# Second-norm input stage: merged output-row loads, a three-deep PSUM ring in the last layer, and filler matmuls to keep the tensor engine clocked up

A Trainium2 kernel in raw Bass, reviewed for correctness before it was run.

## The reference

~~~python
import jax, jax.numpy as jnp
from jax import lax
import numpy as np
D_MODEL = 1024
BATCH = 1
SEQ = 1024
DEPTH = 2
DEC_BATCH = 8
DEC_SEQ = 1
PAST_LEN = 4096
PAGE_SIZE = 128
HEAD_DIM = 64
N_Q_HEADS = 8
N_KV_HEADS = 2
Q_PER_KV = N_Q_HEADS // N_KV_HEADS
ATTN_DIM = N_Q_HEADS * HEAD_DIM
KV_DIM = N_KV_HEADS * HEAD_DIM
CONV_GROUPS = 8
CONV_DIM = CONV_GROUPS * HEAD_DIM
MIX_DIM = ATTN_DIM + CONV_DIM
IN_DIM = ATTN_DIM + 2 * KV_DIM + 3 * CONV_DIM
WINDOW = 128
ATTN_BLOCK = 128
CONV_K = 3
ROPE_THETA = 10000.0
N_GROUPS = 4
EXPERTS_PER_GROUP = 8
N_EXPERTS = N_GROUPS * EXPERTS_PER_GROUP
TOP_K = 2
D_EXPERT = 512
MOE_BLOCK = 256
LN_EPS = 1e-5
DEEPNORM_ALPHA = (2 * DEPTH) ** 0.25
DEEPNORM_BETA = (8 * DEPTH) ** -0.25
kernel_name = 'hymba_swa_sinkconv_hmoe_step'
def layer_norm(x, g, b):
    xf = x.astype(jnp.float32)
    mu = xf.mean(-1, keepdims=True)
    var = jnp.square(xf - mu).mean(-1, keepdims=True)
    return ((xf - mu) * lax.rsqrt(var + LN_EPS) * g + b).astype(x.dtype)
def rope(x, pos):
    half = HEAD_DIM // 2
    inv = ROPE_THETA ** (-jnp.arange(half, dtype=jnp.float32) / half)
    ang = pos.astype(jnp.float32)[:, None] * inv[None, :]
    cos = jnp.cos(ang)[:, None, :]
    sin = jnp.sin(ang)[:, None, :]
    x1 = x[..., :half].astype(jnp.float32)
    x2 = x[..., half:].astype(jnp.float32)
    return jnp.concatenate([x1 * cos - x2 * sin, x2 * cos + x1 * sin], -1).astype(x.dtype)
def in_projection(x, w_in, pos):
    bsz, n = x.shape[:2]
    z = x @ w_in
    cuts = [ATTN_DIM, ATTN_DIM + KV_DIM, ATTN_DIM + 2 * KV_DIM,
            ATTN_DIM + 2 * KV_DIM + CONV_DIM, ATTN_DIM + 2 * KV_DIM + 2 * CONV_DIM]
    q, k, v, gate_b, gate_c, h = jnp.split(z, cuts, axis=-1)
    q = rope(q.reshape(bsz, n, N_Q_HEADS, HEAD_DIM), pos)
    k = rope(k.reshape(bsz, n, N_KV_HEADS, HEAD_DIM), pos)
    v = v.reshape(bsz, n, N_KV_HEADS, HEAD_DIM)
    return q, k, v, gate_b, gate_c * h
def sink_attention(q, k, v, mask, sinks):
    bsz, nb, nq = q.shape[:3]
    qg = q.reshape(bsz, nb, nq, N_KV_HEADS, Q_PER_KV, HEAD_DIM)
    s = jnp.einsum('bnqkgd,bnskd->bnkgqs', qg, k,
                   preferred_element_type=jnp.float32) * (HEAD_DIM ** -0.5)
    s = jnp.where(mask[None, :, None, None], s, -jnp.inf)
    sink = sinks.astype(jnp.float32).reshape(1, 1, N_KV_HEADS, Q_PER_KV, 1, 1)
    m = jnp.maximum(s.max(-1, keepdims=True), sink)
    p = jnp.exp(s - m)
    p = p / (p.sum(-1, keepdims=True) + jnp.exp(sink - m))
    o = jnp.einsum('bnkgqs,bnskd->bnqkgd', p.astype(v.dtype), v)
    return o.reshape(bsz, nb * nq, ATTN_DIM)
def window_attention_prompt(q, k, v, sinks):
    bsz, n = q.shape[:2]
    nb = n // ATTN_BLOCK
    qb = q.reshape(bsz, nb, ATTN_BLOCK, N_Q_HEADS, HEAD_DIM)
    def band(t):
        tb = t.reshape(bsz, nb, ATTN_BLOCK, N_KV_HEADS, HEAD_DIM)
        prev = jnp.pad(tb[:, :-1], ((0, 0), (1, 0), (0, 0), (0, 0), (0, 0)))
        return jnp.concatenate([prev, tb], axis=2)
    blk = jnp.arange(nb)[:, None, None]
    qpos = blk * ATTN_BLOCK + jnp.arange(ATTN_BLOCK)[None, :, None]
    kpos = (blk - 1) * ATTN_BLOCK + jnp.arange(2 * ATTN_BLOCK)[None, None, :]
    d = qpos - kpos
    mask = (kpos >= 0) & (d >= 0) & (d <= WINDOW)
    return sink_attention(qb, band(k), band(v), mask, sinks)
def causal_conv(u_ext, w):
    n = u_ext.shape[1] - (CONV_K - 1)
    return sum(u_ext[:, j:j + n] * w[j] for j in range(CONV_K))
def mixer_prompt(x, w_in, w_o, sinks, conv_w):
    n = x.shape[1]
    pos = jnp.arange(n)
    q, k, v, gate_b, u = in_projection(x, w_in, pos)
    a = window_attention_prompt(q, k, v, sinks)
    c = causal_conv(jnp.pad(u, ((0, 0), (CONV_K - 1, 0), (0, 0))), conv_w)
    mix = jnp.concatenate([a, gate_b * c], -1) @ w_o
    buf = min(WINDOW, n)
    return mix, k[:, -buf:], v[:, -buf:], u[:, -(CONV_K - 1):]
def mixer_sample(x, k_cache, v_cache, conv_state, w_in, w_o, sinks, conv_w):
    n = x.shape[1]
    pos = PAST_LEN + jnp.arange(n)
    q, k, v, gate_b, u = in_projection(x, w_in, pos)
    buf = k_cache.shape[1]
    kk = jnp.concatenate([k_cache, k], 1)
    vv = jnp.concatenate([v_cache, v], 1)
    kpos = PAST_LEN - buf + jnp.arange(buf + n)
    d = pos[:, None] - kpos[None, :]
    mask = ((d >= 0) & (d <= WINDOW))[None]
    a = sink_attention(q[:, None], kk[:, None], vv[:, None], mask, sinks)
    u_ext = jnp.concatenate([conv_state, u], 1)
    c = causal_conv(u_ext, conv_w)
    mix = jnp.concatenate([a, gate_b * c], -1) @ w_o
    return mix, kk[:, -buf:], vv[:, -buf:], u_ext[:, -(CONV_K - 1):]
def hier_moe(x, w_rg, b_rg, w_re, b_re, w_gate, w_up, w_down):
    bsz, n, dm = x.shape
    x2 = x.reshape(bsz * n, dm)
    t = x2.shape[0]
    g_prob = jax.nn.softmax((x2 @ w_rg + b_rg).astype(jnp.float32), -1)
    grp = jnp.argmax(g_prob, -1)
    p_grp = jnp.take_along_axis(g_prob, grp[:, None], -1)
    e_logits = (x2 @ w_re + b_re).astype(jnp.float32).reshape(t, N_GROUPS, EXPERTS_PER_GROUP)
    e_logits = jnp.take_along_axis(e_logits, grp[:, None, None], 1)[:, 0]
    top_p, top_i = lax.top_k(jax.nn.softmax(e_logits, -1), TOP_K)
    gate = p_grp * top_p / top_p.sum(-1, keepdims=True)
    expert = grp[:, None] * EXPERTS_PER_GROUP + top_i
    a_n = t * TOP_K
    flat_e = expert.reshape(a_n)
    flat_tok = jnp.arange(a_n) // TOP_K
    order = jnp.argsort(flat_e)
    se = flat_e[order]
    counts = jnp.bincount(flat_e, length=N_EXPERTS)
    blk = max(8, min(MOE_BLOCK, a_n // N_EXPERTS))
    n_blocks = -(-a_n // blk) + N_EXPERTS
    padded = (counts + blk - 1) // blk * blk
    pad_end = jnp.cumsum(padded)
    pad_start = pad_end - padded
    start = jnp.cumsum(counts) - counts
    dest = pad_start[se] + jnp.arange(a_n) - start[se]
    xs = jnp.zeros((n_blocks * blk, dm), x2.dtype).at[dest].set(x2[flat_tok[order]])
    block_e = jnp.minimum(jnp.searchsorted(pad_end, jnp.arange(n_blocks) * blk, side='right'),
                          N_EXPERTS - 1)
    def expert_mlp(args):
        xb, e = args
        h = jax.nn.silu(xb @ w_gate[e]) * (xb @ w_up[e])
        return h @ w_down[e]
    ys = lax.map(expert_mlp, (xs.reshape(n_blocks, blk, dm), block_e)).reshape(n_blocks * blk, dm)
    y_sorted = ys[dest] * gate.reshape(a_n)[order][:, None].astype(x2.dtype)
    y = jnp.zeros((t, dm), x2.dtype).at[flat_tok[order]].add(y_sorted)
    return y.reshape(bsz, n, dm)
def setup_inputs(seed: int = 0) -> dict:
    key = jax.random.key(seed)
    ks = jax.random.split(key, 20)
    def nrm(k, shape, scale):
        return jax.random.normal(k, shape, jnp.float32) * scale
    buf = min(WINDOW, PAST_LEN)
    return {
        'x_prompt': nrm(ks[0], (BATCH, SEQ, D_MODEL), 1.0),
        'x_sample': nrm(ks[1], (DEC_BATCH, DEC_SEQ, D_MODEL), 1.0),
        'cache_k_win': nrm(ks[2], (DEPTH, DEC_BATCH, buf, N_KV_HEADS, HEAD_DIM), 1.0),
        'cache_v_win': nrm(ks[3], (DEPTH, DEC_BATCH, buf, N_KV_HEADS, HEAD_DIM), 1.0),
        'state_conv': nrm(ks[4], (DEPTH, DEC_BATCH, CONV_K - 1, CONV_DIM), 1.0),
        'w_in': nrm(ks[5], (DEPTH, D_MODEL, IN_DIM), D_MODEL ** -0.5),
        'w_o': nrm(ks[6], (DEPTH, MIX_DIM, D_MODEL), MIX_DIM ** -0.5 * DEEPNORM_BETA),
        'attn_sinks': nrm(ks[7], (DEPTH, N_Q_HEADS), 0.5),
        'conv_w': nrm(ks[8], (DEPTH, CONV_K, CONV_DIM), CONV_K ** -0.5),
        'ln1_g': 1.0 + nrm(ks[9], (DEPTH, D_MODEL), 0.02),
        'ln1_b': nrm(ks[10], (DEPTH, D_MODEL), 0.02),
        'w_router_group': nrm(ks[11], (DEPTH, D_MODEL, N_GROUPS), D_MODEL ** -0.5),
        'b_router_group': nrm(ks[12], (DEPTH, N_GROUPS), 0.01),
        'w_router_expert': nrm(ks[13], (DEPTH, D_MODEL, N_EXPERTS), D_MODEL ** -0.5),
        'b_router_expert': nrm(ks[14], (DEPTH, N_EXPERTS), 0.01),
        'w_gate': nrm(ks[15], (DEPTH, N_EXPERTS, D_MODEL, D_EXPERT), D_MODEL ** -0.5),
        'w_up': nrm(ks[16], (DEPTH, N_EXPERTS, D_MODEL, D_EXPERT), D_MODEL ** -0.5),
        'w_down': nrm(ks[17], (DEPTH, N_EXPERTS, D_EXPERT, D_MODEL), D_EXPERT ** -0.5 * DEEPNORM_BETA),
        'ln2_g': 1.0 + nrm(ks[18], (DEPTH, D_MODEL), 0.02),
        'ln2_b': nrm(ks[19], (DEPTH, D_MODEL), 0.02),
    }
def reference(x_prompt, x_sample, cache_k_win, cache_v_win, state_conv,
              w_in, w_o, attn_sinks, conv_w, ln1_g, ln1_b,
              w_router_group, b_router_group, w_router_expert, b_router_expert,
              w_gate, w_up, w_down, ln2_g, ln2_b):
    xp, xs = x_prompt, x_sample
    kp, vp, cp, ks_, vs_, cs_ = [], [], [], [], [], []
    for l in range(DEPTH):
        moe_w = (w_router_group[l], b_router_group[l], w_router_expert[l], b_router_expert[l],
                 w_gate[l], w_up[l], w_down[l])
        mix, k_buf, v_buf, c_buf = mixer_prompt(xp, w_in[l], w_o[l], attn_sinks[l], conv_w[l])
        xp = layer_norm(DEEPNORM_ALPHA * xp + mix, ln1_g[l], ln1_b[l])
        xp = layer_norm(DEEPNORM_ALPHA * xp + hier_moe(xp, *moe_w), ln2_g[l], ln2_b[l])
        kp.append(k_buf)
        vp.append(v_buf)
        cp.append(c_buf)
        mix, k_buf, v_buf, c_buf = mixer_sample(xs, cache_k_win[l], cache_v_win[l], state_conv[l],
                                                w_in[l], w_o[l], attn_sinks[l], conv_w[l])
        xs = layer_norm(DEEPNORM_ALPHA * xs + mix, ln1_g[l], ln1_b[l])
        xs = layer_norm(DEEPNORM_ALPHA * xs + hier_moe(xs, *moe_w), ln2_g[l], ln2_b[l])
        ks_.append(k_buf)
        vs_.append(v_buf)
        cs_.append(c_buf)
    return (xp, xs, jnp.stack(kp), jnp.stack(vp), jnp.stack(cp),
            jnp.stack(ks_), jnp.stack(vs_), jnp.stack(cs_))
_drawn_inputs = setup_inputs
def setup_inputs(seed=0):
    import zlib
    import numpy as np
    out = dict(_drawn_inputs(seed))
    spreads = {}
    factors = {'attn_sinks': 42.527, 'b_router_expert': 16.948, 'b_router_group': 8.0}
    for name, (base, spread) in spreads.items():
        noise = np.random.default_rng([zlib.crc32(name.encode()), seed]).standard_normal(out[name].shape)
        drawn = base * np.exp(spread * noise) if base else spread * noise
        out[name] = __import__('jax').numpy.asarray(drawn.astype(out[name].dtype))
    for name, factor in factors.items():
        out[name] = (out[name] * factor).astype(out[name].dtype)
    return out
~~~

## The kernel before

This version passed the check below.

Parts that the change does not touch are left out, as marked.

~~~python
from contextlib import ExitStack, contextmanager
import numpy as np
import concourse.bass as bass
from concourse import mybir
F32 = mybir.dt.float32
I32 = mybir.dt.int32
ALU = mybir.AluOpType
ACT = mybir.ActivationFunctionType
AX = mybir.AxisListType
P = 128
DM = 1024
KD = DM // P
DEPTH = 2
SEQ = 1024
NS = 8
T = SEQ + NS
NB = SEQ // P
NT = NB + 1
HD, NH, NKV = 64, 8, 2
QPK = NH // NKV
NG, NE_G = 4, 8
NE = NG * NE_G
DE = 512
FD = DE // P
NR = NG + NE
CG = 4
NTILE = 6 + 3 * CG
CH = T // 3
NCH = 3
OVER = 22
FIRST = 2
WIDE = 18
NPAIR = NE - WIDE
NMID = FIRST + NPAIR
TAIL = NE - 6
TURNS3 = ((NE + 2) // 3, (NE + 1) // 3, NE // 3)
HALF = P // 2
QUART = P // 4
MID = HALF + QUART
FULL = FIRST + 2
EARLY_PAIRS = 6
NBLK = NE + OVER
ALPHA = (2 * DEPTH) ** 0.25
EPS = 1e-5
EPS2 = EPS / ALPHA ** 2
OVER_STEPS = 28
BIG = 1e30
BASE = 2
NONE = 4096
EARLY = NT - 2
PAST = 4096
SUMMED = 5
def rows_in(l, t):
    return 16 + (64 if t < SUMMED else 16) * l
def settle(eng, passed):
    eng.sem_inc(passed, 1)
class Steps:
    def __init__(self, eng, sem, passed=None):
        self.eng, self.sem, self.base, self.n, self.passed = eng, sem, 0, 0, passed
    def mark(self, ins):
        ins.then_inc(self.sem, 1)
        self.n += 1
    def wait(self):
        self.eng.wait_ge(self.sem, self.base + self.n)
        if self.passed is not None:
            settle(self.eng, self.passed)
    def link(self, ins):
        self.mark(ins)
        self.wait()
    @contextmanager
    def loop(self, count, per):
        base, n = self.base, self.n
# ... lines 73 to 79 left out
def build(nc, a):
    ctx = ExitStack()
    with ctx:
        def sb(name, shape, dt=F32):
            return ctx.enter_context(nc.sbuf_tensor(name, shape, dt))
        def sem(name):
            return ctx.enter_context(nc.semaphore(name))
        def ds(i, n):
            return bass.ds(i, n)
        rows_of = a["ytok"].rearrange("k t d -> (k t) d")
        ident = sb("ident", [P, P])
        ones = sb("ones", [P, P])
        both = sb("both", [P, HALF])
        both8 = sb("both8", [2 * NS, NS])
        upper = sb("upper", [P, P])
        iota = sb("iota", [P, P])
        masks = sb("masks", [P, 3, 2 * P])
        cosT = sb("cosT", [P, T])
        sinT = sb("sinT", [P, T])
# ... lines 99 to 102 left out
        half_mask = sb("half_mask", [64, 2])
        sinks = sb("sinks", [P, DEPTH * NH])
        sinkc = sb("sinkc", [64, DEPTH])
        convw = sb("convw", [P, DEPTH, CG, 3])
        wr = sb("wr", [P, DEPTH, KD, NR])
        br = sb("br", [P, DEPTH, NR])
        lnp = sb("lnp", [P, 4, DM])
        mhalf = sb("mhalf", [P, 1])
# ... lines 111 to 186 left out
        L = at(3456, NT, NE)
# ... lines 188 to 191 left out
        M = ws(0, NT, NE)
# ... lines 193 to 230 left out
        ROTATED = FIRST3 + [(c, ch) for c in (3, 4) for ch in range(NCH)]
        TURNED_WITH = {(1, 0): 3, (2, 0): 4, (0, 1): 5, (1, 1): 6, (2, 1): 7, (0, 2): 8}
        ps = ctx.enter_context(nc.psum_tensor("ps", [P, 8, 512], F32))
# ... lines 234 to 250 left out
        N_CONST = 17
        block = ctx.enter_context(nc.Block())
        SIGNALS = {
# ... lines 254 to 278 left out
        def _(sp):
# ... lines 280 to 293 left out
            def x_tile(t):
                sp.dma_start(xin[t][0:tile_rows(t)], a["x_all"][t * P:t * P + tile_rows(t), :]
                             ).then_inc(s[f"l2_in{t}"], 16)
            def w_tile(c, slot, done):
                sp.wait_ge(s["proj_mm"], BASE + done)
                settle(sp, s["sp_passed"])
                sp.dma_start(wring[:, slot], a["w_in"][c]).then_inc(s[f"w_in{slot}"], 16)
            sp.dma_start(ident[:], a["c_ident"]).then_inc(s["ident_in"], 16)
            for t in range(3):
                x_tile(t)
# ... lines 304 to 310 left out
            for l in range(DEPTH):
# ... lines 312 to 354 left out
                sp.dma_start(a["o_vs"][l, :, P - 1, :], vnew).then_inc(s["small_out"], 16)
                sp.dma_start(a["o_kp"][l], zT[:, 0, SEQ - P:SEQ]).then_inc(s["small_out"], 16)
                sp.dma_start(a["o_vp"][l], zT[:, 5, SEQ - P:SEQ]).then_inc(s["small_out"], 16)
                sp.wait_ge(s["copied"], BASE + 16)
                sp.wait_ge(s["conv_done"], BASE + (l + 1) * CG)
# ... lines 360 to 394 left out
                def ranked_expert(n):
# ... lines 396 to 398 left out
                    else:
                        col = (FULL, WIDE)[n % 2] + pair - (1 if pair <= EARLY_PAIRS else 2)
                    return sp.value_load(order[0:1, col:col + 1], min_val=0, max_val=NE - 1)
                sp.wait_ge(s["order_ready"], BASE + l + 1)
                settle(sp, s["sp_passed"])
# ... lines 404 to 410 left out
                down_in(NE - 1, 1, ranked_expert(NE - 1))
                if l < DEPTH - 1:
                    sp.wait_ge(s["dn_mm"], BASE + NE * (l + 1) - 1 + 2)
                    for slot in range(3):
# ... lines 415 to 424 left out
                        e = sp.value_load(over[0:1, ds(o, 1)], min_val=0, max_val=NE - 1)
                        for dst, w in ((wg[2], "w_gate"), (wu[2], "w_up")):
                            sp.dma_start(dst, a[w][l, e].rearrange("(p k) f -> p k f", p=P)
                                         ).then_inc(s["ov_w"], 16)
                        sp.dma_start(wd[0], a["w_down"][l, e].rearrange("(p k) f -> p k f", p=P)
                                     ).then_inc(s["ov_w"], 16)
                with sp.Else():
                    sp.sem_inc(s["ov_w"], 48 * OVER)
                sp.wait_ge(s["ov_out"], BASE + OVER * (l + 1))
                settle(sp, s["sp_passed"])
                sp.wait_ge(s["sc_out0"], 16 * (NE // 2) * (l + 1))
                sp.wait_ge(s["sc_out1"], 16 * (NE // 2) * (l + 1))
                settle(sp, s["sp_passed"])
                def first_in(t):
                    sp.dma_start(xin[t][0:tile_rows(t)], rows_of[t * P:t * P + tile_rows(t), :]
                                 ).then_inc(s[f"l2_in{t}"], 16)
                def both_in(t):
                    if t == NB:
                        for k in range(2):
                            sp.dma_start(both_s[k * NS:(k + 1) * NS], a["ytok"][k, SEQ:T, :]
                                         ).then_inc(s[f"l2_in{t}"], 16)
                        return
                    for tile, r0 in ((xin[t], t * P), (second[t], t * P + HALF)):
                        for k in range(2):
                            sp.dma_start(tile[k * HALF:(k + 1) * HALF], a["ytok"][k, r0:r0 + HALF, :]
                                         ).then_inc(s[f"l2_in{t}"], 16)
                if l < DEPTH - 1:
                    for t in range(SUMMED):
                        both_in(t)
                        if 0 < t < SUMMED:
                            first_in(SUMMED + t - 1)
                else:
                    for t in range(NT):
                        both_in(t)
                for t in range(NT):
                    sp.wait_ge(s["x2_ready"], BASE + NT * (l + 1) + t + 1)
                    settle(sp, s["sp_passed"])
                    sp.dma_start(a["y_all"][l + 1, t * P:t * P + tile_rows(t), :], xin[t][0:tile_rows(t)]
                                 ).then_inc(s["x2_out"], 16)
                sp.wait_ge(s["x2_out"], BASE + 16 * NT * (l + 1))
                settle(sp, s["sp_passed"])
        @block.tensor
        def _(pe):
            raise_to_base(pe, "tensor")
            mm = nc.tensor.matmul
            tr = nc.tensor.transpose
            pe.sem_inc(s["proj_mm"], 6)
            pe.sem_inc(s["wo_mm"], 2)
            pe.sem_inc(s["gu_mm"], 6)
            pe.sem_inc(s["dn_mm"], 2)
            pe.sem_inc(s["xg_mm"], 2)
            pe.wait_ge(s["ident_in"], BASE + 16)
            settle(pe, s["pe_passed"])
            def outputs_summed(l, t):
                ring = 4 if l == DEPTH - 1 else 2
                pe.wait_ge(s[f"l2_in{t}"], BASE + rows_in(l, t) + (64 if t < NB else 32))
                if t >= ring:
                    pe.wait_ge(s["l2_used"], BASE + NT * l + t - ring + 1)
                settle(pe, s["pe_passed"])
                for h in range(2):
                    bank, cols = 2 * (t % ring) + h, slice(h * 512, (h + 1) * 512)
                    if t == NB:
                        last = mm(ps[0:NS, bank, :], both8[:], both_s[:, cols], start=True, stop=True)
                    else:
                        mm(ps[0:HALF, bank, :], both[:], xin[t][:, cols], start=True, stop=True)
                        last = mm(ps[HALF:P, bank, :], both[:], second[t][:, cols], start=True, stop=True)
                last.then_inc(s["l2_mm"], 1)
            for l in range(DEPTH):
                def x_turned(t):
                    rows = P if t < NB else NS
                    bank = 4 + 2 * (t % 2) if l == 0 else 4
                    pe.wait_ge(s["x2_ready"], BASE + NT * l + t + 1)
                    pe.wait_ge(s["xt_a"], BASE + NT * l + t + (1 if l == 0 else 2))
                    if rows < P:
                        settle(pe, s["pe_passed"])
                    for k in range(KD):
                        last = tr(ps[:, bank + k // 4, (k % 4) * P:(k % 4) * P + rows],
                                  xin[t][0:rows, k * P:(k + 1) * P], ident[0:rows, 0:rows])
                    last.then_inc(s["xt_mm"], 1)
                def first_project(c, ch, needs):
                    i = NCH * ch + c
                    pe.wait_ge(s[f"w_in{c}"], BASE + 16 * (6 * l + 1))
                    bank = c if l == 0 else 6 + i % 2
                    pe.wait_ge(s["act_ev"], BASE + NTILE * NCH * l + 6 + max(i - (2 if l == 0 else 1), 0))
                    pe.wait_ge(s["xt_a"], BASE + NT * l + 2 + needs)
                    for k in range(KD):
                        last = mm(ps[:, bank, 0:CH], wring[:, c, k * P:(k + 1) * P],
                                  xT[:, k, ch * CH:(ch + 1) * CH], start=(k == 0), stop=(k == KD - 1))
                    last.then_inc(s["proj_mm"], 1)
                for t in range(3):
                    if l > 0:
                        outputs_summed(l - 1, t + 2)
                    x_turned(t)
                for c, ch in FIRST3:
                    if (c, ch) in TURNED_WITH:
                        x_turned(TURNED_WITH[c, ch])
                    first_project(c, ch, (3, 6, 9)[ch])
                pe.wait_ge(s["const_in"], BASE + 16 * N_CONST)
                pe.wait_ge(s["init"], BASE + 5)
                def project(c, slot, half, turn):
                    pe.wait_ge(s[f"w_in{slot}"], BASE + 16 * (6 * l + turn + 1))
                    for ch in range(NCH):
                        pe.wait_ge(s["act_ev"], BASE + (l * NTILE + c) * NCH + ch + 1)
                        for k in range(KD):
                            last = mm(ps[:, 3 * half + ch, 0:CH], wring[:, slot, k * P:(k + 1) * P],
                                      xT[:, k, ch * CH:(ch + 1) * CH], start=(k == 0), stop=(k == KD - 1))
                        last.then_inc(s["proj_mm"], 1)
                for c in range(3, 6):
                    project(c, c % 3, c % 2, c // 3)
                def sample_scores():
                    pe.wait_ge(s["smp_q"], BASE + l + 1)
# ... lines 536 to 540 left out
                def sample_probs():
                    pe.wait_ge(s["smp_p"], BASE + l + 1)
                    settle(pe, s["pe_passed"])
                    tr(ps[:, 7, 0:64], ssn[:, 0:P], ident[0:64, 0:64])
                    mm(ps[0:NS, 7, 64:128], sel8[:], diag, start=True, stop=True)
                    tr(ps[0:NS, 7, 128:256], zT[:, 5, SEQ:T], ident[:]).then_inc(s["smp_t"], 1)
                def sample_values():
                    pe.wait_ge(s["smp_pt"], BASE + l + 1)
                    for b in range(NS):
                        mm(ps[0:64, 7, 256:384], ptz[:, b * 64:(b + 1) * 64], vS[:, b, :], start=(b == 0), stop=False)
                    mm(ps[0:64, 7, 256:384], pnew, vnew, start=False, stop=True).then_inc(s["smp_o"], 1)
                def sample_turned():
                    pe.wait_ge(s["smp_sel"], BASE + l + 1)
                    settle(pe, s["pe_passed"])
                    tr(ps[0:64, 7, 384:448], osel, ident[0:64, 0:64]).then_inc(s["smp_ot"], 1)
                def first_values_transposed():
                    pe.wait_ge(s["smp_mix"], BASE + l + 1)
                    tr(ps[:, 6, 0:P], zT[:, 5, 0:P], ident[:]).then_inc(s["v_t"], 1)
                def first_scores(h):
                    pe.wait_ge(s["v_ev"], BASE + NB * l + 1)
                    pe.wait_ge(s["rope_done"], BASE + 15 * (l + 1))
                    pe.wait_ge(s["ot_half"], BASE + l + h)
                    for j in range(QPK):
                        last = mm(ps[:, 6 + j // 2, (j % 2) * 256:(j % 2) * 256 + 256],
                                  zT[h * HD:(h + 1) * HD, 1 + j, 0:P], zT[h * HD:(h + 1) * HD, 0, 0:2 * P],
                                  start=True, stop=True)
                    last.then_inc(s["s_mm"], 1)
                def first_probs_transposed(h):
                    pe.wait_ge(s["p_norm"], BASE + 2 * NB * l + h + 1)
                    for j in range(QPK):
                        for w in range(2):
                            last = tr(ps[:, 6 + j // 2, (j % 2) * 256 + w * P:(j % 2) * 256 + (w + 1) * P],
                                      sS0[:, j, w * P:(w + 1) * P], ident[:])
                    last.then_inc(s["pt_mm"], 1)
                def first_weighted_values(h):
# ... lines 576 to 595 left out
                def values_transposed(b, routed):
                    pe.wait_ge(s["lg_ev"], BASE + NT * l + routed)
                    tr(ps[:, 4, 0:P], zT[:, 5, block(b)], ident[:]).then_inc(s["v_t"], 1)
                def scores(b):
                    pe.wait_ge(s["pt_ev"], BASE + 2 * (NB * l + b))
# ... lines 601 to 669 left out
                def sample_x1_transposed():
# ... lines 671 to 673 left out
                    for k in range(KD):
                        last = tr(ps[:, 4, 192 + k * NS:192 + (k + 1) * NS], x1[0:NS, 0, k * P:(k + 1) * P],
                                  ident[0:NS, 0:NS])
                    last.then_inc(s["x1t_mm"], 2)
                def x1_transposed(pos, slot, rows):
# ... lines 679 to 682 left out
                    for k in range(KD):
                        last = tr(ps[:, 6 + k // 4, (k % 4) * P:(k % 4) * P + rows],
                                  x1[0:rows, slot, k * P:(k + 1) * P], ident[0:rows, 0:rows])
                        if k % 4 == 3:
                            last.then_inc(s["x1t_mm"], 1)
# ... lines 688 to 715 left out
                        out_project(b, P)
                        probs_transposed(b)
                        route(b - 1, P, b + 1)
                        weighted_values(b)
                x1_transposed(7, 1, P)
                def ranks_within(part, bank, tiles):
                    pe.wait_ge(s["rk_m"], BASE + 2 * l + part + 1)
                    n = (tiles.stop - tiles.start) * NE
                    mm(ps[:, bank, 0:n], upper[:], M[:, tiles].rearrange("p t e -> p (t e)"), start=True, stop=False)
                    mm(ps[:, bank, 0:n], ones[:], before[:, tiles].rearrange("p t e -> p (t e)"), start=False, stop=True
                       ).then_inc(s["rk_c"], 1)
                def placed(part, tiles):
                    pe.wait_ge(s["rk_r"], BASE + 2 * l + part + 1)
                    for k in range(2):
                        for t in range(tiles.start, tiles.stop):
                            last = mm(ps[:, 1, 0:2 * NE], slot_of[:, k, t], block_of[:, k, t].rearrange("p q e -> p (q e)"),
                                      start=(part == 0 and k == 0 and t == 0), stop=(part == 1 and k == 1 and t == NT - 1))
                    last.then_inc(s["rk_inv"], 1)
                def keep_busy(n):
                    for _ in range(n):
                        mm(ps[:, 5, 0:256], ident[:], masks[:, 0, :], start=True, stop=True)
                early, late = slice(0, EARLY), slice(EARLY, NT)
                out_project(8, P, ((11, lambda: ranks_within(0, 0, early)),))
                route(7, P, NB)
                placed(0, early)
                keep_busy(5)
                x1_transposed(8, 0, P)
                keep_busy(2)
                route(8, P, NB)
                keep_busy(11)
                ranks_within(1, 2, late)
                pe.wait_ge(s["rk_total"], BASE + l + 1)
                mm(ps[:, 3, 0:NE], ones[:], total[:, 0], start=True, stop=True)
                mm(ps[0:64, 3, NE:NE + 1], total.rearrange("p a e -> p (a e)"), ones[:, 0:1], start=True, stop=True
                   ).then_inc(s["rk_count"], 1)
                placed(1, late)
                pe.wait_ge(s["rk_perm"], BASE + l + 1)
                settle(pe, s["pe_passed"])
                mm(ps[0:1, 3, 64:64 + NE], cols64[0:NE, 2:3], perm[0:NE, 0:NE], start=True, stop=True)
                mm(ps[:, 3, 96:96 + NE], ones[0:NE], dplace, start=True, stop=True).then_inc(s["rk_order"], 1)
                pe.wait_ge(s["rk_found"], BASE + l + 1)
                settle(pe, s["pe_passed"])
                tr(ps[0:64, 2, 128:256], found, ident[:]).then_inc(s["rk_turned"], 1)
                pe.wait_ge(s["rk_foundT"], BASE + l + 1)
                settle(pe, s["pe_passed"])
                mm(ps[:, 2, 256:320], foundT, perm, start=True, stop=True).then_inc(s["rk_ranked"], 1)
                keep_busy(7)
                pe.wait_ge(s["ranked_ready"], BASE + l + 1)
                settle(pe, s["pe_passed"])
                def gathered(e, slot, turn, rows):
# ... lines 766 to 771 left out
                    for k in range(KD):
                        last = tr(ps[:, k // 4, (k % 4) * P:(k % 4) * P + rows],
                                  xg_by_row[slot + 2 * (turn % 2)][0:rows, k],
                                  ident[0:rows, 0:rows])
                    last.then_inc(s["xg_mm"], 1)
                def gate_up(e, slot, slot3, turn3, rows, m):
# ... lines 778 to 870 left out
                def at_slots(e):
                    return (e % 3, (e + 1) % 3), (e // 3, (e + 1) // 3)
                def three_pairs(i, e0, m0):
                    for j in range(0, 6, 2):
# ... lines 875 to 904 left out
                with pe.If(pe.value_load(over[0:1, OVER:OVER + 1], min_val=0, max_val=OVER) > 0):
# ... lines 906 to 915 left out
                    with pe.Fori(0, OVER) as o:
                        n = OVER * l + o
                        pe.wait_ge(s["ov_xin"], BASE + n + 1)
                        for k in range(KD):
                            last = tr(ps[:, k // 4, (k % 4) * P:(k % 4 + 1) * P], xg_by_row[0][:, k], ident[:])
                        last.then_inc(s["ov_xt"], 1)
                        pe.wait_ge(s["ov_xa"], BASE + n + 1)
                        pe.wait_ge(s["ov_w"], BASE + 48 * (n + 1))
                        for f in range(FD):
                            for w, bank in ((wg, 2), (wu, 4)):
                                for k in range(KD):
                                    last = mm(ps[:, bank, f * P:(f + 1) * P], w[2].rearrange("p k (c f) -> p k f c", f=FD)[:, k, f],
                                              xgT[:, 0, k], start=(k == 0), stop=(k == KD - 1))
                        last.then_inc(s["ov_gu"], 1)
                        pe.wait_ge(s["ov_h"], BASE + n + 1)
                        for h in range(2):
                            for f in range(FD):
                                last = mm(ps[:, 6 + h, :], hT[:, f], wd[0][:, f, h * 512:(h + 1) * 512],
                                          start=(f == 0), stop=(f == FD - 1))
                        last.then_inc(s["ov_dn"], 1)
                with pe.Else():
                    pe.sem_inc(s["ov_inv"], 1)
                    pe.sem_inc(s["ov_xt"], OVER)
                    pe.sem_inc(s["ov_gu"], OVER)
                    pe.sem_inc(s["ov_dn"], OVER)
                for t in range(2 if l < DEPTH - 1 else NT):
                    outputs_summed(l, t)
        @block.scalar
        def _(act):
            raise_to_base(act, "scalar")
            act.sem_inc(s["xt_a"], 2)
            act.sem_inc(s["act_ev"], 6)
            for l in range(DEPTH):
                def evict(c, half, dst):
                    for ch in range(NCH):
                        n = (l * NTILE + c) * NCH + ch
                        act.wait_ge(s["proj_mm"], BASE + n + 1 + 6)
                        nc.scalar.copy(dst[:, ch * CH:(ch + 1) * CH], ps[:, 3 * half + ch, 0:CH]
                                       ).then_inc(s["act_ev"], 1)
                def x_evict(t):
                    rows = P if t < NB else NS
                    bank = 4 + 2 * (t % 2) if l == 0 else 4
                    act.wait_ge(s["xt_mm"], BASE + NT * l + t + 1)
                    nc.scalar.copy(xT[:, :, t * P:t * P + rows],
                                   ps[:, bank:bank + 2, :].rearrange("p a (k t) -> p (a k) t", k=4)[:, :, 0:rows]
                                   ).then_inc(s["xt_a"], 1)
                for t in range(3):
# ... lines 963 to 1098 left out
                for e in range(TAIL, NE):
                    silu(e, (MID, HALF)[e % 2], e // 2 + 1)
                    if e < NE - 1:
                        xg_evict(e + 1, (e + 1) % 2, (HALF, MID)[e % 2])
                    ht_evict(e, (MID, HALF)[e % 2])
                with act.If(act.value_load(over[0:1, OVER:OVER + 1], min_val=0, max_val=OVER) > 0):
                    with act.Fori(0, OVER) as o:
                        n = OVER * l + o
                        act.wait_ge(s["ov_xt"], BASE + n + 1)
                        nc.scalar.copy(xgT[:, 0].rearrange("p k t -> p (k t)"),
                                       ps[:, 0:2, :].rearrange("p a b -> p (a b)")).then_inc(s["ov_xa"], 1)
                        act.wait_ge(s["ov_gu"], BASE + n + 1)
                        nc.scalar.activation(sg, ps[:, 2, :], ACT.Silu
                                             ).then_inc(s["ov_silu"], 1)
                with act.Else():
                    act.sem_inc(s["ov_xa"], OVER)
                    act.sem_inc(s["ov_silu"], OVER)
                def summed(t, r):
                    return ps[r, 2 * (t % 4):2 * (t % 4) + 2, :].rearrange("p a b -> p (a b)")
                def added2(t):
                    r = slice(0, P if t < NB else NS)
                    act.wait_ge(s["l2_mm"], BASE + SUMMED * l + t + 1)
                    act.wait_ge(s["x2_ready"], BASE + NT * l + NT + max(t - 3, 0))
                    act.wait_ge(s["l2_sum"], BASE + t - 1)
                    nc.scalar.activation(passed_over[r, 0], summed(t, r), ACT.Copy, accum_out=sums[r, t % 4, 0:1]
                                         ).then_inc(s["l2_sum"], 1)
                def mean2(t):
                    r = slice(0, P if t < NB else NS)
                    act.wait_ge(s["l2_sum"], BASE + t)
                    nc.scalar.mul(sums[r, t % 4, 1:2], sums[r, t % 4, 0:1], -1.0 / DM).then_inc(s["l2_mean"], 1)
                def squared2(t):
                    r = slice(0, P if t < NB else NS)
                    act.wait_ge(s["l2_mean"], BASE + t)
                    act.wait_ge(s["l2_square"], BASE + t - 1)
                    nc.scalar.activation(passed_over[r, 1], summed(t, r), ACT.Square, bias=sums[r, t % 4, 1:2],
                                         accum_out=sums[r, t % 4, 2:3]).then_inc(s["l2_square"], 1)
                if l == DEPTH - 1:
                    added2(1)
                    mean2(1)
# ... lines 1138 to 1143 left out
        def _(dve):
# ... lines 1145 to 1152 left out
            for t in range(NT):
                dve.wait_ge(s[f"l2_in{t}"], BASE + 16)
                dve.sem_inc(s["x2_ready"], 1)
            dve.wait_ge(s["init"], BASE + 5)
            dve.wait_ge(s["const_in"], BASE + 16 * N_CONST)
            settle(dve, s["dve_passed"])
            for k in range(2):
                step.mark(v.tensor_scalar(token[:, k, 1:NT], tokens1[:, 0:NB], float(k * T - 1 - NONE), None, ALU.add))
                step.mark(v.tensor_scalar(token[:, k, 0:1], tokens1[:, NB:NT], float(k * T - 1 - NONE), None, ALU.add))
            step.mark(v.tensor_tensor(both[:], ident[:, 0:HALF], ident[:, HALF:P], ALU.add))
            step.mark(v.tensor_tensor(both8[:], ident[0:2 * NS, 0:NS], ident[0:2 * NS, NS:2 * NS], ALU.add))
            step.mark(v.tensor_scalar(bias_row[:], rank_desc[:], NE - FIRST + 0.5, 1e6, ALU.is_gt, ALU.mult))
            for h in range(2):
                step.mark(v.tensor_tensor(perm[:, h * NE:(h + 1) * NE], ident[0:64, h * NE:(h + 1) * NE],
                                          rank_desc[0:64], ALU.mult))
            step.wait()
            step.mark(v.tensor_tensor(bias_row[:], bias_row[:], rank_desc[:], ALU.add))
            step.mark(v.tensor_reduce(cols64[:, 3:4], perm, AX.X, ALU.add))
            step.mark(v.tensor_reduce(cols64[:, 1:2], ident[0:64, NE:64], AX.X, ALU.add))
            step.wait()
            step.mark(v.tensor_scalar(cols64[:, 0:1], cols64[:, 3:4], NE - FIRST + 0.5, 1e6, ALU.is_gt, ALU.mult))
# ... lines 1174 to 1183 left out
            for l in range(DEPTH):
# ... lines 1185 to 1207 left out
                def sample_weights():
# ... lines 1209 to 1211 left out
                    step.link(v.tensor_scalar(ssn, ss, smp[:, 5:6], None, ALU.mult))
                    v.tensor_scalar(diag, ident[0:64, 0:64], ssn[:, P:P + 1], None, ALU.mult).then_inc(s["smp_p"], 1)
                    dve.wait_ge(s["smp_t"], BASE + l + 1)
                    step.mark(v.tensor_copy(ptz.rearrange("p (b x) -> p b x", b=NS)[:, :, 0:NH],
# ... lines 1216 to 1227 left out
                def convolved(g):
# ... lines 1229 to 1241 left out
                    v.tensor_tensor(gT[:, g, 0:SEQ], acc, bbuf[:, 0:SEQ], ALU.mult)
                    v.tensor_tensor(gT[:, g, SEQ:T], accs, bbuf[:, SEQ:T], ALU.mult).then_inc(s["conv_done"], 1)
                def values(b, slot):
                    n = NB * l + b
                    dve.wait_ge(s["v_t"], BASE + n + 1)
                    dve.wait_ge(s["pv_mm"], BASE + n)
                    v.tensor_copy(vnat[:, slot], ps[:, 4, 0:P]).then_inc(s["v_ev"], 1)
                def largest(b, h, mask, S, bank):
                    dve.wait_ge(s["s_mm"], BASE + 2 * (NB * l + b) + h + 1)
                    step.link(v.scalar_tensor_tensor(
# ... lines 1252 to 1359 left out
                def routed(tiles, part):
# ... lines 1361 to 1394 left out
                    dve.sem_inc(s["rk_m"], 1)
                def placed(tiles, part, bank):
                    n = tiles.stop - tiles.start
                    dve.wait_ge(s["rk_exp"], BASE + 2 * l + part + 1)
# ... lines 1399 to 1571 left out
                with dve.If(dve.value_load(over[0:1, OVER:OVER + 1], min_val=0, max_val=OVER) > 0):
# ... lines 1573 to 1575 left out
                    def each(ap):
                        return ap.rearrange("p (k t) -> p k t", k=2)
                    for row, out in ((places, home), (ovs[:, 4], base)):
                        tt(over_prod, row.unsqueeze(1).unsqueeze(1).broadcast_to([P, 2, NT, NE]), chosen[:], ALU.mult)
# ... lines 1580 to 1614 left out
                        v.tensor_tensor(hT.rearrange("p f t -> p (f t)"), ps[:, 4, :], sg, ALU.mult).then_inc(s["ov_h"], 1)
                        dve.wait_ge(s["ov_dn"], BASE + n + 1)
                        v.tensor_scalar(ys[:, 0], ps[:, 6:8, :].rearrange("p a b -> p (a b)"),
                                        gates[:, ds(o + NE, 1)], None, ALU.mult).then_inc(s["ov_y"], 1)
                        dve.wait_ge(s["ov_y"], BASE + 2 * n + 1)
                        v.scalar_tensor_tensor(ys[:, 0], xg[0], first_row[:, ds(o + NE, 1)], ys[:, 0],
                                               ALU.mult, ALU.add).then_inc(s["ov_y"], 1)
                with dve.Else():
                    dve.sem_inc(s["dve_step"], OVER_STEPS)
                    dve.sem_inc(s["ov_m"], 1)
                    dve.sem_inc(s["ov_idx"], 1)
                    dve.sem_inc(s["ov_h"], OVER)
                    dve.sem_inc(s["ov_y"], 2 * OVER)
                def on_tensor(t):
                    return l == DEPTH - 1 or t < SUMMED
                def summed(t, r):
                    if not on_tensor(t):
                        return xin[t][r]
                    ring = 4 if l == DEPTH - 1 else 2
                    return ps[r, 2 * (t % ring):2 * (t % ring) + 2, :].rearrange("p a b -> p (a b)")
                def statistics2(t, r, p):
                    if on_tensor(t):
                        dve.wait_ge(s["l2_mm"], BASE + SUMMED * l + t + 1)
                    else:
                        dve.wait_ge(s[f"l2_both{t}"], 16 * (l + 1))
                    dve.wait_ge(s["l2_stat"], BASE + NT * l + p)
                    for h in range(2):
                        step.mark(v.bn_stats(stat[r, 6 * h:6 * h + 6], summed(t, r)[:, h * 512:(h + 1) * 512]))
                    step.wait()
                    settle(dve, s["dve_passed"])
                    v.bn_aggr(mv[r, p % 2], stat[r]).then_inc(s["l2_stat"], 1)
                def shifted2(t, r, p):
                    if l < DEPTH - 1 or p == 0:
                        dve.wait_ge(s["l2_stat"], BASE + NT * l + p + 1)
                        shift, by = mv[r, p % 2, 0:1], ALU.subtract
                    else:
                        dve.wait_ge(s["l2_square"], BASE + p)
# ... lines 1652 to 1660 left out
                statistics2(0, rows_at[0], 0)
                if l < DEPTH - 1:
                    for p in range(1, NT):
                        shifted2(p - 1, rows_at[p - 1], p - 1)
# ... lines 1665 to 1678 left out
        def _(pool):
# ... lines 1680 to 1683 left out
            pool.wait_ge(s["init"], BASE + 5)
            for l in range(DEPTH):
                for i, (r, ch) in enumerate(ROTATED):
                    cols = slice(ch * CH, (ch + 1) * CH)
# ... lines 1688 to 1697 left out
                step.mark(g.memset(ptz, 0.0))
                step.mark(g.tensor_copy(kTs[:, :, P], zT[:, 0, SEQ:T]))
                step.link(g.memset(qz, 0.0))
                for h in range(NKV):
                    ins = g.tensor_copy(
                        qz[h * HD:(h + 1) * HD].rearrange("p (b x) -> p b x", b=NS)[:, :, h * QPK:(h + 1) * QPK],
                        zT[h * HD:(h + 1) * HD, 1:5, SEQ:T].rearrange("p j b -> p b j"))
                    step.link(ins)
                pool.sem_inc(s["smp_q"], 1)
# ... lines 1707 to 1819 left out
                def second_added(t):
                    rows = P if t < NB else NS
                    pool.wait_ge(s[f"l2_in{t}"], BASE + rows_in(l + 1, t))
                    settle(pool, s["pool_passed"])
                    g.dma_start(xin[t][0:rows], rows_of[T + t * P:T + t * P + rows, :], accum_op=ALU.add
# ... lines 1825 to 1829 left out
def kernel(**inputs):
# ... lines 1831 to 1834 left out
    L = DEPTH
    f32 = _np.float32
    A, KV, C = NH * HD, NKV * HD, CG * P
# ... lines 1838 to 1858 left out
    arrays = {
# ... lines 1860 to 1863 left out
        "sinkc": _np.tile(f["attn_sinks"], (1, NS)).T,
# ... lines 1865 to 1875 left out
        "c_iota": _np.tile(_np.arange(P, dtype=f32), (P, 1)),
        "c_masks": masks.astype(f32),
        "c_cos": _np.cos(ang), "c_sin": _np.sin(ang),
        "c_desc": _np.tile(_np.arange(NE, 0, -1, dtype=f32), (P, 1)),
        "c_tok1": _np.tile(tok + 1, (1, 2)).astype(f32),
        "c_k": _np.tile(_np.repeat(_np.arange(2, dtype=f32), NT), (P, 1)),
# ... lines 1882 to 1891 left out
    for name, v in arrays.items():
        feed[f"in_{name}"] = v = _np.ascontiguousarray(v)
        aps[name] = nc.dram_tensor(f"in_{name}", v.shape, mybir.dt.from_np(v.dtype), kind="ExternalInput").ap()
    for name, shape in outs.items():
        aps[name] = nc.dram_tensor(f"out_{name}", shape, F32, kind="ExternalOutput").ap()
    aps["xs1"] = nc.dram_tensor("xs1", (T, DM), F32).ap()
    aps["ytok"] = nc.dram_tensor("ytok", (2, T, DM), F32).ap()
# ... lines 1899 to 1912 left out
~~~

## The change

The two expert-output copies of each token half are now fetched by one DMA that walks both planes of `ytok`, so each tile costs two loads instead of four and the sample tile costs one. The last layer's ring of summed tiles shrinks from four bank pairs to three. That leaves banks 6 and 7 free, and `keep_busy` matmuls go into bank 7 while the tensor engine waits for scatters and loads. The aim is less DMA issue time and a tensor clock that stays warm through the second normalisation and into the next layer.

~~~diff
--- before.py
+++ after.py
@@ -50,9 +50,9 @@
 EARLY = NT - 2
 PAST = 4096
 SUMMED = 5
 def rows_in(l, t):
-    return 16 + (64 if t < SUMMED else 16) * l
+    return 16 + (32 if t < SUMMED else 16) * l
 def settle(eng, passed):
     eng.sem_inc(passed, 1)
 class Steps:
     def __init__(self, eng, sem, passed=None):
@@ -439,16 +439,14 @@
                     sp.dma_start(xin[t][0:tile_rows(t)], rows_of[t * P:t * P + tile_rows(t), :]
                                  ).then_inc(s[f"l2_in{t}"], 16)
                 def both_in(t):
                     if t == NB:
-                        for k in range(2):
-                            sp.dma_start(both_s[k * NS:(k + 1) * NS], a["ytok"][k, SEQ:T, :]
-                                         ).then_inc(s[f"l2_in{t}"], 16)
+                        sp.dma_start(both_s, a["ytok"][:, SEQ:T, :]
+                                     ).then_inc(s[f"l2_in{t}"], 16)
                         return
                     for tile, r0 in ((xin[t], t * P), (second[t], t * P + HALF)):
-                        for k in range(2):
-                            sp.dma_start(tile[k * HALF:(k + 1) * HALF], a["ytok"][k, r0:r0 + HALF, :]
-                                         ).then_inc(s[f"l2_in{t}"], 16)
+                        sp.dma_start(tile, a["ytok"][:, r0:r0 + HALF, :]
+                                     ).then_inc(s[f"l2_in{t}"], 16)
                 if l < DEPTH - 1:
                     for t in range(SUMMED):
                         both_in(t)
                         if 0 < t < SUMMED:
@@ -474,11 +472,14 @@
             pe.sem_inc(s["dn_mm"], 2)
             pe.sem_inc(s["xg_mm"], 2)
             pe.wait_ge(s["ident_in"], BASE + 16)
             settle(pe, s["pe_passed"])
+            def keep_busy(n, bank=5):
+                for _ in range(n):
+                    mm(ps[:, bank, 0:256], ident[:], masks[:, 0, :], start=True, stop=True)
             def outputs_summed(l, t):
-                ring = 4 if l == DEPTH - 1 else 2
-                pe.wait_ge(s[f"l2_in{t}"], BASE + rows_in(l, t) + (64 if t < NB else 32))
+                ring = 3 if l == DEPTH - 1 else 2
+                pe.wait_ge(s[f"l2_in{t}"], BASE + rows_in(l, t) + (32 if t < NB else 16))
                 if t >= ring:
                     pe.wait_ge(s["l2_used"], BASE + NT * l + t - ring + 1)
                 settle(pe, s["pe_passed"])
                 for h in range(2):
@@ -513,8 +514,9 @@
                     last.then_inc(s["proj_mm"], 1)
                 for t in range(3):
                     if l > 0:
                         outputs_summed(l - 1, t + 2)
+                        keep_busy(1, 7)
                     x_turned(t)
                 for c, ch in FIRST3:
                     if (c, ch) in TURNED_WITH:
                         x_turned(TURNED_WITH[c, ch])
@@ -730,11 +732,8 @@
                         for t in range(tiles.start, tiles.stop):
                             last = mm(ps[:, 1, 0:2 * NE], slot_of[:, k, t], block_of[:, k, t].rearrange("p q e -> p (q e)"),
                                       start=(part == 0 and k == 0 and t == 0), stop=(part == 1 and k == 1 and t == NT - 1))
                     last.then_inc(s["rk_inv"], 1)
-                def keep_busy(n):
-                    for _ in range(n):
-                        mm(ps[:, 5, 0:256], ident[:], masks[:, 0, :], start=True, stop=True)
                 early, late = slice(0, EARLY), slice(EARLY, NT)
                 out_project(8, P, ((11, lambda: ranks_within(0, 0, early)),))
                 route(7, P, NB)
                 placed(0, early)
@@ -937,10 +936,12 @@
                     pe.sem_inc(s["ov_inv"], 1)
                     pe.sem_inc(s["ov_xt"], OVER)
                     pe.sem_inc(s["ov_gu"], OVER)
                     pe.sem_inc(s["ov_dn"], OVER)
+                keep_busy(24, 7)
                 for t in range(2 if l < DEPTH - 1 else NT):
                     outputs_summed(l, t)
+                    keep_busy(1, 7)
         @block.scalar
         def _(act):
             raise_to_base(act, "scalar")
             act.sem_inc(s["xt_a"], 2)
@@ -1113,9 +1114,9 @@
                 with act.Else():
                     act.sem_inc(s["ov_xa"], OVER)
                     act.sem_inc(s["ov_silu"], OVER)
                 def summed(t, r):
-                    return ps[r, 2 * (t % 4):2 * (t % 4) + 2, :].rearrange("p a b -> p (a b)")
+                    return ps[r, 2 * (t % 3):2 * (t % 3) + 2, :].rearrange("p a b -> p (a b)")
                 def added2(t):
                     r = slice(0, P if t < NB else NS)
                     act.wait_ge(s["l2_mm"], BASE + SUMMED * l + t + 1)
                     act.wait_ge(s["x2_ready"], BASE + NT * l + NT + max(t - 3, 0))
@@ -1629,9 +1630,9 @@
                     return l == DEPTH - 1 or t < SUMMED
                 def summed(t, r):
                     if not on_tensor(t):
                         return xin[t][r]
-                    ring = 4 if l == DEPTH - 1 else 2
+                    ring = 3 if l == DEPTH - 1 else 2
                     return ps[r, 2 * (t % ring):2 * (t % ring) + 2, :].rearrange("p a b -> p (a b)")
                 def statistics2(t, r, p):
                     if on_tensor(t):
                         dve.wait_ge(s["l2_mm"], BASE + SUMMED * l + t + 1)
~~~

## The check

The check is the build for the chip, then a run in the instruction-level simulator with its race detector on. The run must end, and the outputs must be finite and agree with the reference within bounds. The ways it can end:

A. it passes
B. a data race: two accesses to the same memory (SBUF, PSUM or DRAM) that nothing orders, a PSUM bank conflict among them
C. a semaphore race: a wait that different increments can meet, or an increment or clear that is not ordered with a wait and can change what the wait sees
D. deadlock or hang: instructions wait on each other for ever, whether the build finds the cycle, the simulator stops, or the run times out
E. NaN or inf turns up in an output or on the way
F. wrong values: finite, but they differ from the reference by more than the check allows
G. a read of memory that was never written or still holds another tile's data, or an access out of bounds
H. the build refuses the kernel: no space, an operand or instruction that the hardware rules do not allow, or a check of the builder such as low-precision accumulation
I. the chip stops the program with an error

## The review, before the run

**Filler matmuls against bank 7 (least trusted).** `keep_busy(24, 7)` follows the overflow `If`/`Else` with no wait of its own. It writes `ps[:, 7, 0:256]` on all 128 partitions, so any earlier reader of bank 7 must already have finished.

- **Overflow path taken.** The last trip writes `ps[:, 6 + h, :]` and increments `ov_dn`. The vector engine then reads `ps[:, 6:8, :]` into `ys[:, 0]`. Nothing makes the tensor engine wait for that read (`ov_y`) before the filler, so this path races for certain.
- **Overflow path not taken.** The `Else` only increments semaphores. The last ordinary expert's down-projection comes just before it. Its banks are in omitted lines. The transposes take banks 0–1, and the overflow copy uses 2 and 4 for gate and up and 6–7 for down, so 6–7 is the natural home for the ordinary down result too.
- The scalar tail loop shows only `silu`, `xg_evict` and `ht_evict`, so the vector engine most likely drains that result. It can do so only after the last down matmul has completed, while the filler is queued right behind that matmul.
- Before the change, the tensor engine's next PSUM write was in `outputs_summed`, behind `l2_in`. SP starts those loads only after `sc_out0` and `sc_out1`, so all draining was already ordered. The filler steps in front of that wait.
- Gate, up and transpose banks would be safe, because the last down matmul depends on their readers. Banks 6 and 7 are the pair without that protection. The Trainium skill's PSUM page says the chip does not arbitrate two engines on one bank and quadrant, so a semaphore must order them. A race would also overwrite columns 512–767 of that expert's output.

**Other fillers.** `keep_busy(1, 7)` between summed tiles is safe. Layer 0 sums into banks 0–3, the last layer into 0–5, and layer 1's `x_turned` uses 4–5. `first_project` later takes bank 7 with `start=(k == 0)` in tensor program order. `masks` and `ident` are loaded before any call.

**Ring of three.** The tensor, scalar and vector sides all use modulus 3 in the last layer. Tile 3 reuses banks 0–1 and waits for `l2_used` ≥ BASE+9+1, that is, tile 0 used. For p > 0 the vector shift waits for `l2_square`, so the scalar engine's reads come first. `sums` keeps modulus 4, matching `max(t - 3, 0)`. With a scalar lookahead of one tile, `added2(4)` needs tile 1 used, which needs only the earlier `squared2(1)`. No cycle is visible.

**Load counts.**
- Layer 0, t < 5: 16 + 32 = 48 arrives, and the wait is 16 + 32.
- Layer 1, t < 5: 16 + 32 + 32 = 80, and the wait is 48 + 32.
- Layer 1, t = 5..7: 16 + 16 + 32 = 64, and the wait is 32 + 32.
- Layer 1, t = 8: 16 + 16 + 16 = 48, and the wait is 32 + 16.
- `second_added` covers only tiles whose term stays 16.

Each wait asks for the full sum of its DMAs, so partial completions cannot satisfy it.

**Merged DMA.** The source is [2, 64, 1024] and the destination is [128, 1024]. Element counts agree, and row-major order gives partition 64k + r, which is what `both` adds. `both_s` has 16 rows, matching `both8`. The destination steps partitions only in dim 0. A builder that demands equal shapes would refuse this, which is the second risk. By the Trainium skill's DMA page, an outer source dimension of 2 limits the copy to two engines. That costs speed, not correctness.

**Reads and numerics.** Every row of `xin`, `second` and `both_s` is still written before the sum. The arithmetic is unchanged, and filler results are never read.

Chances: A 27%, B 52%, C 3%, D 3%, E 1%, F 4%, G 1%, H 8%, I 1%.

Forecast: B.

## The result

The version failed with a data race.

~~~text
PsumBankConflict: PSUM bank conflict (core 0): DVE READ(ps) and the earlier PE WRITE(ps) both use PSUM bank 7, partitions 64-95, and nothing orders them: the earlier instruction is PE instruction #3588 and engine DVE is only synchronized with PE instructions through #3578. Two engines may not access one 2048-byte PSUM bank within the same 32-partition quadrant at the same time, reads included and whether or not their bytes overlap (here partitions 0-127 on PE and 64-127 on DVE): the bank is one single-ported RAM per partition and the hardware does not arbitrate. On trn2 the NEFF runs to completion and NRT reports TRAINIUM_NC_ERROR_TYPE_PSUM_COLLISION (NRT_EXEC_COMPLETED_WITH_ERR, code 1004), a colliding read can return corrupted data and a colliding Activation or DVE write is mostly dropped; measured for every pairing of a PE write, an Activation read or write and a DVE read or write in one block, clean across quadrants and across banks. Order the two with a semaphore wait, or put them on different banks. (neuron-cc's scheduler fences such pairs, in a pass concourse does not run; Tile serializes the accesses to each PSUM bank.)
Prior Instruction I-7494 :  PE Matmult out=[dt.float32@ps_set+3584:[[4096, 128], [1, 256]]] in=[dt.float32@masks_set:[[768, 128], [1, 256]], dt.float32@ident_set:[[128, 128], [1, 128]]] start_tensor_calc=True stop_tensor_calc=True tile_size=(128, 128) tile_position=(0, 0) 
Current Instruction I-15613 : DVE TensorScalarPtr out=[dt.float32@arena_set+39280:[[40960, 64], [1, 512]]] in=[dt.float32@lnp_set+1536:[[4096, 64], [1, 512]], dt.float32@first_row_set+31:[[54, 64], [1, 1]], dt.float32@ps_set+265728:[[4096, 64], [1, 512]]] op0=AluOpType.mult reverse0=False op1=AluOpType.add reverse1=False apply_transpose=False is_tensor_scalar_addr=False is_scalar_tensor_tensor=True is_tensor_tensor_scan=False negate_second_output=False  update:S[y_d]++1
~~~

## The repair

A later version passed the same check. Against the failing version:

~~~diff
--- before.py
+++ after.py
@@ -931,19 +931,19 @@
                             for f in range(FD):
                                 last = mm(ps[:, 6 + h, :], hT[:, f], wd[0][:, f, h * 512:(h + 1) * 512],
                                           start=(f == 0), stop=(f == FD - 1))
                         last.then_inc(s["ov_dn"], 1)
                 with pe.Else():
                     pe.sem_inc(s["ov_inv"], 1)
                     pe.sem_inc(s["ov_xt"], OVER)
                     pe.sem_inc(s["ov_gu"], OVER)
                     pe.sem_inc(s["ov_dn"], OVER)
-                keep_busy(24, 7)
+                keep_busy(24, 3)
                 for t in range(2 if l < DEPTH - 1 else NT):
                     outputs_summed(l, t)
                     keep_busy(1, 7)
         @block.scalar
         def _(act):
             raise_to_base(act, "scalar")
             act.sem_inc(s["xt_a"], 2)
             act.sem_inc(s["act_ev"], 6)
             for l in range(DEPTH):
~~~

## Why

**The fault.** `keep_busy(24, 7)` was added on the tensor engine straight after the overflow `If`/`Else`. No wait stands between the end of the `Else` (four `sem_inc` lines) and these matmuls. Each one writes `ps[:, bank, 0:256]` on all 128 partitions.

**Which bank.** `ps` has 8 × 512 = 4096 fp32 elements per partition.

- The PE write starts at `ps_set+3584`, and 3584 = 7 × 512. Its operands are `masks_set` and `ident_set`, as in `keep_busy`.
- The DVE read starts at `ps_set+265728` = 64 × 4096 + 3584. That is bank 7, partitions 64–127, all 512 columns.
- Partitions 64–95 are the lowest quadrant the two share.

**Who reads.** The DVE instruction multiplies by `first_row_set+31` and adds the PSUM operand. The overflow code uses columns `o + NE`, that is 32 and up. Column 31 is `NE - 1`, so the read is very likely the drain of the last ordinary expert's down-projection, second 512 columns. Its code line is left out above; it signals `y_d`.

**How the order was lost.** The drain waits for work the tensor engine has done, and the tool says DVE knows PE only through #3578. Nothing makes PE wait for the drain before #3588. In the version before, the next tensor writes in this place were in `outputs_summed`. That function waits for `l2_in{t}`, whose loads SP issues after `sc_out0` and `sc_out1`, the scatter counts for all experts of the layer. The filler was placed ahead of that wait.

This is more than a bank conflict. The filler has `start=True` and overwrites columns 0–255 of bank 7, which the drain may still have to read.

**The repair.** One line changes: `keep_busy(24, 7)` becomes `keep_busy(24, 3)`. The filler and the drain remain unordered, but they no longer share a bank. That cures this fault rather than silencing the check, because bank 7 keeps the down result until it is drained.

Bank 3 needs its own earlier readers finished. The overflow code shown uses banks 0–1, 2, 4 and 6–7. The ordinary gate and up lines are left out. The likely reason bank 3 is safe is that the last down matmul consumes what was read out of those banks. The passing run found no conflict there. `outputs_summed(l, 1)` writes bank 3 later, on the same engine.

**What has nothing to do with it.** The repair leaves in place the merged DMAs, the new `rows_in` counts, the ring of three, and `keep_busy(1, 7)` at both sites. The small fillers each follow an `outputs_summed` call and so inherit its `l2_in` wait.

**Not settled.** The message does not say which layer failed, nor which of the 24 fillers #3588 is. A race of the filler with the overflow drain of `ps[:, 6:8, :]` in the failing version follows from the lines printed wherever the overflow path is taken, but the message reports a different read. Keeping bank 7 and adding a tensor wait for the last drain would also order the reported pair (not run), at the cost of idling the engine; the overflow drain would need a wait of its own.

## On a chip

It can do harm on a chip, depending on timing. The Trainium skill's PSUM page says that a TensorE write and a VectorE read on one bank and quadrant at the same time raise an error and that the read mostly returns wrong data. Even without an exact overlap in time, nothing keeps the filler from overwriting 256 columns of a result not yet drained.

## The review in hindsight

The forecast was right, and the deciding step was: "The filler steps in front of that wait." The review asked what had ordered the drain before the change, found the chain from the scatters through SP's loads to `l2_in`, and saw that the new matmuls sit ahead of it. It also placed the damage at columns 512–767, which agrees with the DVE read of the second 512 columns.

Two points need a remark. It led with the overflow path, which it called a race "for certain"; for a run that takes that path, the printed lines bear this out. The reported read uses `first_row` column 31, so it is not that drain. It fits the ordinary path, where the review had to say "most likely" because the drain's line is left out.

It also called `keep_busy(1, 7)` safe by listing which banks the sums use. The conclusion stands, but the reason it left out is the `l2_in` wait inside the preceding `outputs_summed`; without that wait those fillers could meet the same drain.

## What to carry to other kernels

A matmul whose result nobody reads is still a PSUM write. Before adding one, find the accesses to its bank on every other engine, reads and writes, before and after it, and the wait that orders each of them against it. Work placed in an idle gap can sit ahead of the very wait that ordered the bank. Check for each candidate bank whether the engine has already waited for the earlier accesses; where it has not, another bank, a 32-partition quadrant that those accesses do not touch, or a wait is needed.
